# Interleaving the next slice's weight preparation with the current slice's products in the final gate stage

A Trainium2 kernel in Tile, reviewed for correctness before it was run.

## The reference

~~~python
import jax, jax.numpy as jnp
from jax import lax
import numpy as np
D_MODEL = 1024
BATCH = 1
SEQ = 1024
DEPTH = 1
DEC_BATCH = 8
DEC_SEQ = 8
PAST_LEN = 512
PAGE_SIZE = 128
HEAD_DIM = 64
RW_DIM = D_MODEL // 4
RW_HEADS = RW_DIM // HEAD_DIM
W_LORA = 64
A_LORA = 64
G_LORA = 128
RW_PROJ = 3 * RW_DIM + W_LORA + A_LORA + G_LORA
CONV_DIM = D_MODEL // 4
CONV_GROUPS = CONV_DIM // HEAD_DIM
CONV_K = 3
SB_DIM = D_MODEL // 2
SB_HEADS = SB_DIM // HEAD_DIM
SB_BIAS_INIT = -8.0
MIX_DIM = RW_DIM + CONV_DIM + SB_DIM
IN_COLS = RW_PROJ + 3 * CONV_DIM + 3 * SB_DIM
D_FF = 4 * D_MODEL
PLE_DIM = 256
Q_BLOCK = 128
RMS_EPS = 1e-6
GN_EPS = 64e-5
kernel_name = 'hybrid_rwkv7_shortconv_stickbreak_step'
def rmsnorm(x, g):
    xf = x.astype(jnp.float32)
    y = xf * lax.rsqrt(jnp.mean(xf * xf, axis=-1, keepdims=True) + RMS_EPS)
    return (y * g).astype(x.dtype)
def wkv7_scan(r, decay, k, v, a_vec, b_vec, s0):
    def step(s, inp):
        r_t, w_t, k_t, v_t, a_t, b_t = inp
        sa = jnp.einsum('bhvk,bhk->bhv', s, a_t)
        s = (s * w_t[:, :, None, :] + sa[..., None] * b_t[:, :, None, :]
             + v_t[..., None] * k_t[:, :, None, :])
        y = jnp.einsum('bhvk,bhk->bhv', s, r_t)
        return s, y
    xs = tuple(jnp.moveaxis(t, 1, 0) for t in (r, decay, k, v, a_vec, b_vec))
    s_final, ys = lax.scan(step, s0, xs)
    return jnp.moveaxis(ys, 0, 1), s_final
def rwkv7_mixer(proj, prev_row, s0, lw):
    B, T, _ = proj.shape
    f32 = jnp.float32
    proj = proj.astype(f32)
    prev = jnp.concatenate([prev_row.astype(f32)[:, None], proj[:, :-1]], axis=1)
    xs = proj + (prev - proj) * lw['mu_shift']
    cuts = [RW_DIM, 2 * RW_DIM, 3 * RW_DIM, 3 * RW_DIM + W_LORA, 3 * RW_DIM + W_LORA + A_LORA]
    r, k, v, dw, da, dg = jnp.split(xs, cuts, axis=-1)
    w_log = -jax.nn.softplus(-(lw['w0'] + jnp.tanh(dw) @ lw['w2'])) - 0.5
    decay = jnp.exp(-jnp.exp(w_log))
    a = jax.nn.sigmoid(lw['a0'] + da @ lw['a2'])
    g = jax.nn.sigmoid(dg) @ lw['g2']
    hs = lambda t: t.reshape(B, T, RW_HEADS, HEAD_DIM)
    kk = hs(k * lw['k_k'])
    kk = kk * lax.rsqrt(jnp.sum(kk * kk, axis=-1, keepdims=True) + 1e-12)
    k = k * (1.0 + (a - 1.0) * lw['k_a'])
    rh, kh, vh, ah = hs(r), hs(k), hs(v), hs(a)
    y, s_fin = wkv7_scan(rh, hs(decay), kh, vh, -kk, kk * ah, s0.astype(f32))
    mu = jnp.mean(y, axis=-1, keepdims=True)
    var = jnp.mean(jnp.square(y - mu), axis=-1, keepdims=True)
    yn = ((y - mu) * lax.rsqrt(var + GN_EPS)).reshape(B, T, RW_DIM) * lw['gn_w'] + lw['gn_b']
    bonus = jnp.sum(rh * kh * lw['r_k'], axis=-1, keepdims=True) * vh
    out = (yn + bonus.reshape(B, T, RW_DIM)) * g
    return out, s_fin, proj[:, -1]
def short_conv_mixer(pb, pc, px, conv_prev, conv_w):
    T = px.shape[1]
    u = pc * px
    ext = jnp.concatenate([conv_prev.astype(u.dtype), u], axis=1)
    y = conv_w[0] * ext[:, 0:T]
    for j in range(1, CONV_K):
        y = y + conv_w[j] * ext[:, j:j + T]
    return pb * y, ext[:, -(CONV_K - 1):]
def stick_breaking(q, k, v, past_len, bias):
    B, T, H, d = q.shape
    S = k.shape[1]
    qb = Q_BLOCK if T % Q_BLOCK == 0 else T
    nb = T // qb
    scale = d ** -0.5
    kf = k.astype(jnp.float32)
    vf = v.astype(jnp.float32)
    bias_f = bias.astype(jnp.float32)[None, :, None, None]
    k_pos = jnp.arange(S)
    q_blocks = jnp.moveaxis(q.reshape(B, nb, qb, H, d), 1, 0)
    q_pos_blocks = (past_len + jnp.arange(T)).reshape(nb, qb)
    def block(args):
        q_blk, q_pos = args
        z = jnp.einsum('bqhd,bkhd->bhqk', q_blk.astype(jnp.float32), kf) * scale + bias_f
        mask = k_pos[None, :] < q_pos[:, None]
        log_beta = jnp.where(mask, jax.nn.log_sigmoid(z), -jnp.inf)
        log_keep = jnp.where(mask, jax.nn.log_sigmoid(-z), 0.0)
        later = lax.cumsum(log_keep, axis=3, reverse=True) - log_keep
        wts = jnp.exp(log_beta + later)
        return jnp.einsum('bhqk,bkhd->bqhd', wts, vf)
    out = lax.map(block, (q_blocks, q_pos_blocks))
    return jnp.moveaxis(out, 0, 1).reshape(B, T, H, d).astype(q.dtype)
def decoder_layer(x, p, past_len, shift_prev, wkv_prev, conv_prev, k_past, v_past, lw):
    B, T, _ = x.shape
    h = rmsnorm(x, lw['g_mix'])
    proj = h @ lw['w_in']
    p_rw, p_cv, p_sb = jnp.split(proj, [RW_PROJ, RW_PROJ + 3 * CONV_DIM], axis=-1)
    o_rw, wkv_new, shift_new = rwkv7_mixer(p_rw, shift_prev, wkv_prev, lw)
    cb, cc, cx = jnp.split(p_cv, 3, axis=-1)
    o_cv, conv_new = short_conv_mixer(cb, cc, cx, conv_prev, lw['conv_w'])
    q, k, v = [t.reshape(B, T, SB_HEADS, HEAD_DIM) for t in jnp.split(p_sb, 3, axis=-1)]
    q = rmsnorm(q, lw['q_gain'])
    k = rmsnorm(k, lw['k_gain'])
    if k_past is None:
        k_all, v_all = k, v
    else:
        k_all = jnp.concatenate([k_past.astype(k.dtype), k], axis=1)
        v_all = jnp.concatenate([v_past.astype(v.dtype), v], axis=1)
    o_sb = stick_breaking(q, k_all, v_all, past_len, lw['sb_bias']).reshape(B, T, SB_DIM)
    mixed = jnp.concatenate([o_rw.astype(x.dtype), o_cv.astype(x.dtype), o_sb.astype(x.dtype)], axis=-1)
    x = x + mixed @ lw['w_out']
    h2 = rmsnorm(x, lw['g_mlp'])
    x = x + jnp.square(jax.nn.relu(h2 @ lw['w_up'])) @ lw['w_down']
    gate = jax.nn.sigmoid(rmsnorm(x, lw['g_ple']) @ lw['w_ple_gate'])
    x = x + gate * (p @ lw['w_ple_proj'])
    return (x, k, v, wkv_new.astype(wkv_prev.dtype), shift_new.astype(shift_prev.dtype),
            conv_new.astype(conv_prev.dtype))
def gather_past(cache_l, page_table):
    pages = cache_l[page_table]
    b, n, ps, hh, d = pages.shape
    return pages.reshape(b, n * ps, hh, d)
def run_trunk(x, p, past_len, shift, wkv, conv, cache_k, cache_v, page_table, params):
    ks, vs, wkvs, shifts, convs = [], [], [], [], []
    for l in range(DEPTH):
        lw = {name: arr[l] for name, arr in params.items()}
        if cache_k is None:
            k_past, v_past = None, None
        else:
            k_past = gather_past(cache_k[l], page_table)
            v_past = gather_past(cache_v[l], page_table)
        x, k_new, v_new, wkv_new, shift_new, conv_new = decoder_layer(
            x, p[l], past_len, shift[l], wkv[l], conv[l], k_past, v_past, lw)
        ks.append(k_new)
        vs.append(v_new)
        wkvs.append(wkv_new)
        shifts.append(shift_new)
        convs.append(conv_new)
    return (x, jnp.stack(ks), jnp.stack(vs), jnp.stack(wkvs), jnp.stack(shifts), jnp.stack(convs))
def setup_inputs(seed: int = 0) -> dict:
    key = jax.random.key(seed)
    keys = iter(jax.random.split(key, 48))
    f32 = jnp.float32
    def nrm(shape, scale=1.0):
        return jax.random.normal(next(keys), shape, f32) * scale
    n_pages = PAST_LEN // PAGE_SIZE
    n_phys = (DEC_BATCH * n_pages * 5) // 4
    page_table = jax.random.permutation(next(keys), n_phys)[:DEC_BATCH * n_pages]
    page_table = page_table.reshape(DEC_BATCH, n_pages).astype(jnp.int32)
    return {
        'x_prompt': nrm((BATCH, SEQ, D_MODEL)),
        'x_sample': nrm((DEC_BATCH, DEC_SEQ, D_MODEL)),
        'cache_k': nrm((DEPTH, n_phys, PAGE_SIZE, SB_HEADS, HEAD_DIM)),
        'cache_v': nrm((DEPTH, n_phys, PAGE_SIZE, SB_HEADS, HEAD_DIM)),
        'state_wkv': nrm((DEPTH, DEC_BATCH, RW_HEADS, HEAD_DIM, HEAD_DIM), 0.5),
        'state_shift': nrm((DEPTH, DEC_BATCH, RW_PROJ)),
        'state_conv': nrm((DEPTH, DEC_BATCH, CONV_K - 1, CONV_DIM)),
        'page_table': page_table,
        'p_prompt': nrm((DEPTH, BATCH, SEQ, PLE_DIM)),
        'p_sample': nrm((DEPTH, DEC_BATCH, DEC_SEQ, PLE_DIM)),
        'g_mix': 1.0 + nrm((DEPTH, D_MODEL), 0.1),
        'w_in': nrm((DEPTH, D_MODEL, IN_COLS), D_MODEL ** -0.5),
        'mu_shift': jax.random.uniform(next(keys), (DEPTH, RW_PROJ), f32, 0.0, 1.0),
        'w0': nrm((DEPTH, RW_DIM), 0.5) - 1.0,
        'w2': nrm((DEPTH, W_LORA, RW_DIM), 0.5 * W_LORA ** -0.5),
        'a0': nrm((DEPTH, RW_DIM), 0.5),
        'a2': nrm((DEPTH, A_LORA, RW_DIM), A_LORA ** -0.5),
        'g2': nrm((DEPTH, G_LORA, RW_DIM), G_LORA ** -0.5),
        'k_k': 1.0 + nrm((DEPTH, RW_DIM), 0.1),
        'k_a': 1.0 + nrm((DEPTH, RW_DIM), 0.1),
        'r_k': nrm((DEPTH, RW_HEADS, HEAD_DIM), 0.1),
        'gn_w': 1.0 + nrm((DEPTH, RW_DIM), 0.1),
        'gn_b': nrm((DEPTH, RW_DIM), 0.01),
        'conv_w': nrm((DEPTH, CONV_K, CONV_DIM), CONV_K ** -0.5),
        'q_gain': 1.0 + nrm((DEPTH, HEAD_DIM), 0.1),
        'k_gain': 1.0 + nrm((DEPTH, HEAD_DIM), 0.1),
        'sb_bias': SB_BIAS_INIT + nrm((DEPTH, SB_HEADS), 0.1),
        'w_out': nrm((DEPTH, MIX_DIM, D_MODEL), MIX_DIM ** -0.5),
        'g_mlp': 1.0 + nrm((DEPTH, D_MODEL), 0.1),
        'w_up': nrm((DEPTH, D_MODEL, D_FF), D_MODEL ** -0.5),
        'w_down': nrm((DEPTH, D_FF, D_MODEL), D_FF ** -0.5),
        'g_ple': 1.0 + nrm((DEPTH, D_MODEL), 0.1),
        'w_ple_gate': nrm((DEPTH, D_MODEL, D_MODEL), D_MODEL ** -0.5),
        'w_ple_proj': nrm((DEPTH, PLE_DIM, D_MODEL), PLE_DIM ** -0.5),
    }
def reference(x_prompt, x_sample, cache_k, cache_v, state_wkv, state_shift, state_conv, page_table,
              p_prompt, p_sample, g_mix, w_in, mu_shift, w0, w2, a0, a2, g2, k_k, k_a, r_k,
              gn_w, gn_b, conv_w, q_gain, k_gain, sb_bias, w_out, g_mlp, w_up, w_down, g_ple,
              w_ple_gate, w_ple_proj):
    params = dict(g_mix=g_mix, w_in=w_in, mu_shift=mu_shift, w0=w0, w2=w2, a0=a0, a2=a2, g2=g2,
                  k_k=k_k, k_a=k_a, r_k=r_k, gn_w=gn_w, gn_b=gn_b, conv_w=conv_w,
                  q_gain=q_gain, k_gain=k_gain, sb_bias=sb_bias, w_out=w_out, g_mlp=g_mlp,
                  w_up=w_up, w_down=w_down, g_ple=g_ple, w_ple_gate=w_ple_gate,
                  w_ple_proj=w_ple_proj)
    dt = x_prompt.dtype
    shift0 = jnp.zeros((DEPTH, BATCH, RW_PROJ), dt)
    wkv0 = jnp.zeros((DEPTH, BATCH, RW_HEADS, HEAD_DIM, HEAD_DIM), dt)
    conv0 = jnp.zeros((DEPTH, BATCH, CONV_K - 1, CONV_DIM), dt)
    (y_prompt, k_prompt, v_prompt, wkv_prompt, shift_prompt, conv_prompt) = run_trunk(
        x_prompt, p_prompt, 0, shift0, wkv0, conv0, None, None, None, params)
    (y_sample, k_sample, v_sample, wkv_sample, shift_sample, conv_sample) = run_trunk(
        x_sample, p_sample, PAST_LEN, state_shift, state_wkv, state_conv,
        cache_k, cache_v, page_table, params)
    return (y_prompt, y_sample, k_prompt, v_prompt, wkv_prompt, shift_prompt, conv_prompt,
            k_sample, v_sample, wkv_sample, shift_sample, conv_sample)
_drawn_inputs = setup_inputs
def setup_inputs(seed=0):
    import zlib
    import numpy as np
    out = dict(_drawn_inputs(seed))
    spreads = {}
    factors = {'cache_k': 6.051,
     'cache_v': 4.938,
     'gn_b': 23.275,
     'q_gain': 8.0,
     'sb_bias': 8.0,
     'g_ple': 4.864}
    for name, (base, spread) in spreads.items():
        noise = np.random.default_rng([zlib.crc32(name.encode()), seed]).standard_normal(out[name].shape)
        drawn = base * np.exp(spread * noise) if base else spread * noise
        out[name] = __import__('jax').numpy.asarray(drawn.astype(out[name].dtype))
    for name, factor in factors.items():
        out[name] = (out[name] * factor).astype(out[name].dtype)
    return out
~~~

## The kernel before

This version passed the check below.

Parts that the change does not touch are left out, as marked.

~~~python
import itertools
import math
from contextlib import ExitStack
import concourse.bass as bass
import concourse.tile as tile
from concourse import mybir
from concourse._compat import with_exitstack
from concourse.masks import make_identity
import concourse._compat as _compat
def _warn_once_fixed(msg, *args, **kwargs):
    kwargs.pop("level", None)
_compat.warn_once_per_call_stack = _warn_once_fixed
_compat.log.warn_once_per_call_stack = _warn_once_fixed
bass.log.warn_once_per_call_stack = _warn_once_fixed
F32 = mybir.dt.float32
F32R = mybir.dt.float32r
I32 = mybir.dt.int32
AF = mybir.ActivationFunctionType
ALU = mybir.AluOpType
AX = mybir.AxisListType
PSUM = bass.MemoryType.PSUM
DRAM = bass.MemoryType.DRAM
D = 1024
NP = 1024
NB = 8
NJ = 8
NS = NB * NJ
T = NP + NS
CH = ((0, 384), (384, 384), (768, 320))
C0 = math.exp(-0.5)
RMS_EPS = 1e-6
GN_EPS = 64e-5
PAGES = 4
NA = 15
AA = 2
CA = (5, 4)
AB_ = 2
@with_exitstack
def hybrid_step(ctx: ExitStack, tc: tile.TileContext, I, O):
    nc = tc.nc
    V, S, G, PE, SP = nc.vector, nc.scalar, nc.gpsimd, nc.tensor, nc.sync
# ... lines 42 to 48 left out
    consts = ctx.enter_context(tc.tile_pool(name="consts", bufs=1))
    dram = ctx.enter_context(tc.tile_pool(name="dram", bufs=1, space=DRAM))
    psum = ctx.enter_context(tc.tile_pool(name="psum", bufs=1, space=PSUM))
    def banks(*ids):
        turn = itertools.cycle(ids)
        def take():
            i = next(turn)
            return psum.tile([128, 512], F32, name=f"b{i}", bufs=1)
# ... lines 57 to 63 left out
    def bigs(pool, name):
        return [pool.tile([128, 4, T], F32R, name=f"{name}{g}", tag="big", bufs=4) for g in range(2)]
    ar_s = dram.tile([3, 2, 128, T], F32, name="ar_s")
    bk_s = dram.tile([2, 2, 128, T], F32, name="bk_s")
    bon_s = dram.tile([2, 128, T], F32, name="bon_s")
    g_s = dram.tile([2, 128, T], F32, name="g_s")
    stk_s = dram.tile([2, 8, 2, 64, NP], F32, name="stk_s")
    v_s = dram.tile([8, 8, 128, 128], F32, name="v_s")
    new_s = [dram.tile([NS, 512], F32, name=f"new{n}") for n in range(3)]
    l_s = dram.tile([16, 4, 64, 64], F32, name="l_s"), dram.tile([1, 4, 64, 64], F32, name="l_s1")
    t_s = dram.tile([2, 16, 4, 2, 32, 32], F32, name="t_s"), dram.tile([4, 1, 4, 2, 16, 16], F32, name="t_s1")
    mix_s = dram.tile([8, 128, T], F32, name="mix_s")
    xp_in = I["x_prompt"][0]
    xs_in = I["x_sample"].rearrange("b j d -> (b j) d")
    hpool = tc.alloc_tile_pool(name="hT", bufs=1)
    hT = bigs(hpool, "h_hi"), bigs(hpool, "h_lo")
    wpool = tc.alloc_tile_pool(name="w_in", bufs=1, reuse_waits="tile")
    rp = tc.alloc_tile_pool(name="rw", bufs=1, reuse_waits="tile")
    km = tc.alloc_tile_pool(name="wkv_masks", bufs=1, side="right", reuse_waits="tile")
    xpool = tc.alloc_tile_pool(name="x", bufs=1, side="right", reuse_waits="tile")
    def x_tile(i):
        r = 128 if i < 8 else NS
        xt = xpool.tile([128, D], F32, name="xt", bufs=4)
# ... lines 87 to 89 left out
    gbc = xpool.tile([128, D], F32, name="gbc")
# ... lines 91 to 93 left out
    ident = consts.tile([128, 128], F32)
    make_identity(nc, ident)
    ident_r = consts.tile([128, 128], F32R)
    G.tensor_copy(ident_r, ident)
    bones = consts.tile([128, 128], F32)
# ... lines 99 to 101 left out
    onesq = consts.tile([128, 128], F32)
    G.memset(onesq, 1.0)
    eps_rms = consts.tile([128, 1], F32)
    G.memset(eps_rms, RMS_EPS)
    eps_kk = consts.tile([128, 1], F32)
    G.memset(eps_kk, 1e-12)
    eps_gn = consts.tile([128, 1], F32)
# ... lines 109 to 111 left out
    pcs = consts.tile([128, 2, 24], F32)
    class Weights:
        def __init__(self, pool):
            self.pool = pool
        def load(self, src, nk=8, ncol=256, tag="w", sub=None):
            wh = self.pool.tile([128, nk * ncol], F32R, name="wh", tag=tag + "h", bufs=2)
            wl = self.pool.tile([128, nk * ncol], F32R, name="wl", tag=tag + "l", bufs=2)
            wh3, wl3 = (w[:, :nk * ncol].rearrange("p (k c) -> p k c", k=nk) for w in (wh, wl))
            step = max(1, 1024 // ncol)
            for k0 in range(0, nk, step):
                n = min(step, nk - k0)
                raw = self.pool.tile([128, 1024], F32, name="wr", bufs=2)
# ... lines 124 to 139 left out
    W = Weights(wpool)
# ... lines 141 to 143 left out
    for i in range(9):
# ... lines 145 to 149 left out
        st = xpool.tile([128, 2], F32, name="st", bufs=5)
        h = xpool.tile([128, D], F32, name="h", bufs=3)
        S.activation(h[:r], xt[:r], AF.Square, accum_out=st[:r, 0:1])
        S.activation(st[:r, 1:2], st[:r, 0:1], AF.Sqrt, bias=eps_rms[:r], scale=1.0 / D)
        rs = xpool.tile([128, 1], F32, name="rs", bufs=5)
# ... lines 155 to 168 left out
    prow = consts.tile([nrows, 128], F32)
# ... lines 170 to 176 left out
    par = consts.tile([128, nrows], F32)
# ... lines 178 to 180 left out
    om = consts.tile([128, 10], F32)
    V.tensor_scalar(om[:, 0:8], par[:, col["mu_shift"]:col["mu_shift"] + 8], -1.0, 1.0, op0=ALU.mult, op1=ALU.add)
    V.tensor_scalar(om[:, 8:10], par[:, col["k_a"]:col["k_a"] + 2], -1.0, 1.0, op0=ALU.mult, op1=ALU.add)
    mfull = km.tile([128, 2, 2, 64], F32, name="mfull")
# ... lines 185 to 198 left out
    lvl = km.tile([128, 64], F32, name="lvl")
# ... lines 200 to 202 left out
    id128 = km.tile([128, 64], F32, name="id128")
    for s in range(2):
        G.tensor_copy(id128[64 * s:64 * s + 64, :], ident[64 * s:64 * s + 64, 64 * s:64 * s + 64])
    bp = tc.alloc_tile_pool(name="wkv_base", bufs=1, side="right", reuse_waits="tile")
    def wkv_products(j, am, bm):
        for c0 in (0, 8, 16):
# ... lines 209 to 215 left out
            LT = bp.tile([128, 8, 64], F32, name="LT", bufs=2)
# ... lines 217 to 221 left out
    def wkv_base(pool, nc_, BS, l_s, t_s, tags=("Z", "X", "Q"), bufs=(1, 1, 1)):
        na = 64 // BS
        np_ = nc_ * 4
        P_ = slice(0, na * np_)
        Z = pool.tile([128, BS, BS], F32, name="base_Z", tag=tags[0], bufs=bufs[0])
        X = pool.tile([128, 2, BS, BS], F32, name="base_X", tag=tags[1], bufs=bufs[1])
        Q = pool.tile([128, BS * BS // 4], F32, name="base_Q", tag=tags[2], bufs=bufs[2])
# ... lines 229 to 242 left out
    LW = NP + 2 + NB * (NJ + 2)
    def pe_tile(name, dtype=F32):
        return rp.tile([128, LW], dtype, name=name, tag="pe", bufs=12)
# ... lines 246 to 253 left out
    shT = rp.tile([128, 8, NB], F32, name="shT")
# ... lines 255 to 260 left out
    reset = rp.tile([128, T], F32, name="reset")
# ... lines 262 to 264 left out
    last = rp.tile([9, 1024], F32, name="last")
    def rw_tile(w, m, ct):
# ... lines 267 to 271 left out
        for t0, n in CH:
# ... lines 273 to 281 left out
            if np_ < n:
                x3 = xs[:, NP:T].rearrange("p (b j) -> p b j", j=NJ)
                V.scalar_tensor_tensor(x3, rs3[:, :, 0:8], P1("mu_shift", ct), x3, op0=ALU.mult, op1=ALU.add)
        pt = tr()
        PE.transpose(pt[:9, :128], raw[:, NP:NP + 81:9], ident)
# ... lines 287 to 318 left out
    for j in range(2):
        t_ = slice(0, T)
        kx = rw_tile(W.load(w_in[:, 256 + 128 * j:384 + 128 * j], ncol=128), 0, 2 + j)
        kn = pe_tile("kn")
        S.activation(kn[:, t_], kx[:, t_], AF.Square, scale=P1("k_k", j))
# ... lines 324 to 327 left out
        rk = rp.tile([128, 9, 2], F32, name="rk", bufs=2)
# ... lines 329 to 331 left out
        for a in range(2):
            rb = pe_tile("rb", F32R)
            rbs.append((rb, rp.tile([128, 2, 64], F32R, name=f"rb8{a}")))
# ... lines 335 to 351 left out
        cum = pe_tile("cum")
        V.tensor_tensor_scan(cum[:, t_], reset, sg[j][:, t_], 0.0, op0=ALU.mult, op1=ALU.add)
        pm = sg[j]
        G.tensor_sub(pm[:, t_], cum[:, t_], pm[:, t_])
# ... lines 356 to 364 left out
        if j:
            wkv_base(bp, 16, 32, l_s[0], t_s[0])
        V.tensor_scalar(aa[j][:, t_], aa[j][:, t_], P1("k_a", j), om[:, 8 + j:9 + j], op0=ALU.mult, op1=ALU.add)
        with tc.issue_after(last_l.ins):
            V.tensor_mul(kx[:, t_], kx[:, t_], aa[j][:, t_])
# ... lines 370 to 373 left out
        G.tensor_copy(pcs[:, j, 16:24], cum[:, NP + NJ - 1:T:NJ])
        rx = rw_tile(W.load(w_in[:, 128 * j:128 * j + 128], ncol=128), 0, j)
        V.tensor_mul(cum[:, t_], rx[:, t_], cum[:, t_])
        SP.dma_start(ar_s[0, j], cum[:, t_])
        V.scalar_tensor_tensor(rx[:, t_], rx[:, t_], P1("r_k", j), kx[:, t_], op0=ALU.mult, op1=ALU.mult)
        vx = rw_tile(W.load(w_in[:, 512 + 128 * j:640 + 128 * j], ncol=128), 0, 4 + j)
        SP.dma_start(ar_s[2, j], vx[:, t_])
        for t0, n in CH:
# ... lines 382 to 388 left out
    sbp = tc.alloc_tile_pool(name="sb", bufs=1, reuse_waits="tile")
# ... lines 390 to 395 left out
    def wkv_local(cs, res, local, sample=False):
        ne = len(cs)
        E = range(ne)
        P_ = slice(0, 64 * ne)
# ... lines 400 to 403 left out
        ar = kp.tile([128, ne, 2, 3, 64], F32, name="ar", bufs=1 if sample else 3)
        bk = kp.tile([128, ne, 2, 2, 64], F32, name="bk", bufs=1 if sample else 3)
        TT = kp.tile([128, 4, 2, 64], F32, name="TT", bufs=1 if sample else 3)
# ... lines 407 to 416 left out
        BS = 16 if sample else 32
# ... lines 418 to 423 left out
        AB = kp.tile([128, ne, 4, 192], F32, name="AB", bufs=1 if sample else 3)
        mk = mfull[:, 1 if sample else 0].rearrange("p a t -> p (a t)")[:, None, None, :].to_broadcast([128, ne, 2, 128])
        for both in ((0,), (1,)) if sample else ((0, 1),):
# ... lines 427 to 434 left out
            for s in both:
                V.tensor_mul(AB[:, 0:ne, s:4:2, 64:192], p4s[s][:, 0:ne], mk)
        yield
        pn = local()
        for e in E:
# ... lines 440 to 443 left out
        UV = kp.tile([128, ne, 4, 64], F32, name="UV", bufs=1 if sample else 3)
# ... lines 445 to 450 left out
        S.copy(UV[:, 0:ne], pn[:, 0:256 * ne].rearrange("p (e h c) -> p e h c", e=ne, h=4))
        yield
        px = local()
        for h in range(4):
            for e in E:
                PE.matmul(h4(px)[es(e), h, :], AB[ks(e), e, h, 128:192], UV[ks(e), e, h, :], start=True, stop=True)
        X = kp.tile([128, 4, 64], F32, name="X", bufs=1 if sample else 2)
        S.copy(X[P_], h4(px)[P_])
        if not sample:
            LM = kp.tile([128, 4, 64], F32, name="LM", bufs=1 if sample else 2)
            for e in E:
                V.tensor_mul(LM[es(e)], AB[es(e), e, :, 128:192], lvl[es(e), None, :].to_broadcast([64, 4, 64]))
            yield
            py = local()
            for h in range(4):
                for e in E:
                    PE.matmul(h4(py)[es(e), h, :], LM[es(e), h, :], TT[es(e), h, 1, :], start=True, stop=True)
            Y1 = kp.tile([128, 4, 64], F32, name="Y1", bufs=1 if sample else 2)
            S.copy(Y1, h4(py))
            yield
            pd = local()
            for h in range(4):
                for e in E:
                    PE.matmul(h4(pd)[es(e), h, :], Y1[es(e), h, :], TT[es(e), h, 0, :], start=True, stop=True)
            V.tensor_add(TT[:, :, 0], h4(pd), TT[:, :, 0])
            yield
        else:
            yield
        psv = local()
        p4 = h4(psv, 512)
# ... lines 481 to 487 left out
        Wm = kp.tile([128, 4, 64], F32, name="Wm", bufs=1 if sample else 2)
        V.tensor_copy(Wm[P_], p4[P_, :, 64:128])
        yield
        Rm = kp.tile([128, ne, 2, 64], F32, name="Rm", bufs=1 if sample else 3)
        FT = kp.tile([128, ne, 2, 64], F32, name="FT", bufs=1 if sample else 3)
# ... lines 493 to 503 left out
    def wkv_out(c0, n, Yg, chain):
        N = 2 * n
        t_ = slice(c0, c0 + n)
        gt = kp.tile([128, 2, n], F32, name="gt", bufs=1)
        SP.dma_start(gt[:, :, :n], g_s[:, :, t_].rearrange("j p t -> p j t"))
        bt = kp.tile([128, 2, n], F32, name="bt", bufs=1)
# ... lines 510 to 512 left out
        yc = kp.tile([128, 2, n], F32, name="yc", bufs=2)
        yv = yc[:, :, :n]
        V.scalar_tensor_tensor(yv, j2(pm, N), -1.0 / 64, Yg, op0=ALU.mult, op1=ALU.add)
        yield
        sq = kp.tile([128, 2, n], F32, name="sqy", bufs=1)
        sv = sq[:, :, :n]
# ... lines 519 to 521 left out
        S.activation(sv, j2(pv, N), AF.Sqrt, bias=eps_gn, scale=1.0 / 64)
        yield
        V.reciprocal(sv, sv)
        V.tensor_mul(yv, yv, sv)
        for j in range(2):
            V.tensor_scalar(yv[:, j], yv[:, j], P1("gn_w", j), P1("gn_b", j), op0=ALU.mult, op1=ALU.add)
        G.tensor_add(yv, yv, bt[:, :, :n])
        G.tensor_mul(yv, yv, gt[:, :, :n])
        SP.dma_start(mix_s[0:2, :, t_].rearrange("j p t -> p j t"), yv)
    state = [None]
    def wkv_chain(c, AB, UV, Wm, Rm, FT):
# ... lines 533 to 539 left out
        PG = kp.tile([128, 2, 2, 64], F32, name="PG", bufs=2)
        V.tensor_mul(PG, g4, pcs[:, :, c:c + 2].rearrange("p j e -> p e j")[:, :, :, None].to_broadcast([128, 2, 2, 64]))
        yield
        for e in range(2):
            St = state[0]
# ... lines 545 to 556 left out
            Sn = kp.tile([128, 2, 64], F32, name="St", bufs=3)
            for j in range(2):
                V.scalar_tensor_tensor(Sn[:, j, :], j2(pf)[:, j, :], pcs[:, j, c + e:c + e + 1], PG[:, e, j, :],
                                       op0=ALU.mult, op1=ALU.add)
            state[0] = Sn
            yield
        Yg = kp.tile([128, 2, 128], F32, name="Yg", bufs=2)
        S.copy(Yg.rearrange("p j (e t) -> p e j t", e=2), p4)
        yield
        yield from wkv_out(c * 64, 128, Yg, chain)
    def run(*gens):
        gens = list(gens)
        while gens:
            for g in list(gens):
                if next(g, gens) is gens:
                    gens.remove(g)
    def wkv_prompt_chunks():
        ready = {}
        def locals_(pairs, bank, wait):
            for _ in range(wait):
                yield
            for c in pairs:
                res = []
                yield from wkv_local((c, c + 1), res, bank)
                ready[c] = res
        def chains():
            for c in range(0, 16, 2):
                while c not in ready:
                    yield
                yield from wkv_chain(c, *ready.pop(c))
        steps = chains()
        both = banks(3, 4)
        run(locals_(range(0, 16, 4), both, 0), locals_(range(2, 16, 4), both, 5), steps, steps)
        St = state[0]
# ... lines 591 to 593 left out
        ot = kp.tile([128, 2, 64], F32, name="St", bufs=3)
# ... lines 595 to 597 left out
    def wkv_sample_chunk(bank):
        sp = kp
        wkv_base(kp, 1, 16, l_s[1], t_s[1], ("um", "GS", "um"), (2, 1, 2))
        bm = sp.tile([128, NB, 64], F32, name="bm")
# ... lines 602 to 609 left out
        S0 = sp.tile([128, 2, NB, 64], F32, name="S0")
        for j in range(2):
            pt = bank()
            s_in = sp.tile([128, NB, 64], F32, name="s_in", tag="um", bufs=2)
            for s in range(2):
# ... lines 615 to 620 left out
        res = []
        run(wkv_local((16,), res, bank, True))
        AB, UV, Wm, Rm, _ = res
        Yg = kp.tile([128, 2, 64], F32, name="Yg")
        py = bank()
        for j in range(2):
            for h in (2 * j, 2 * j + 1):
# ... lines 628 to 633 left out
        S.copy(Yg, j2(py))
        run(wkv_out(NP, 64, Yg, bank))
        for j in range(2):
            pg, pf = bank(), bank()
            ums = []
            for h in (2 * j, 2 * j + 1):
                um = sp.tile([128, NB, 64], F32, name="um", tag="um", bufs=2)
# ... lines 641 to 644 left out
            for h in (2 * j, 2 * j + 1):
                bmk = sp.tile([64, NB, 64], F32, name="bmk", bufs=1)
                V.tensor_mul(bmk, AB[0:64, 0, h, None, 0:64].to_broadcast([64, NB, 64]), bm[0:64])
                PE.matmul(pf[hp(h), :], Wm[0:64, h, :], bmk.rearrange("p b k -> p (b k)"), start=True, stop=True)
            FT = sp.tile([128, NB, 64], F32, name="FTs", tag="um", bufs=2)
            V.tensor_add(FT, pf.rearrange("p (b k) -> p b k", b=NB), id128[:, None, :].to_broadcast([128, NB, 64]))
            GS = sp.tile([128, NB, 64], F32, name="GS", bufs=1)
            S.copy(GS.rearrange("p b k -> p (b k)"), pg)
            pn = bank()
            for b in range(NB):
                for s in range(2):
# ... lines 656 to 658 left out
            V.tensor_mul(GS, GS, pcs[:, j, 16:24, None].to_broadcast([128, NB, 64]))
            po = bank()
            for b in range(NB):
                for s in range(2):
                    hs = slice(64 * s, 64 * s + 64)
                    PE.matmul(po[hs, b * 64:b * 64 + 64], GS[hs, b, :], ident[hs, hs], start=True, stop=True)
            so = sp.tile([128, NB, 64], F32, name="so", tag="um", bufs=2)
# ... lines 666 to 669 left out
    kp = tc.alloc_tile_pool(name="wkv", bufs=1, side="right", reuse_waits="tile")
    wkv_prompt_chunks()
    kp.release()
    kp = tc.alloc_tile_pool(name="wkv_s", bufs=1, side="right", reuse_waits="tile")
    ap = tc.alloc_tile_pool(name="att_a", bufs=1, side="right", reuse_waits="tile")
    SB0 = 1792
    gains = sbp.tile([128, 2, 64], F32, name="gains")
    gainT = sbp.tile([128, 2], F32, name="gainT")
# ... lines 678 to 686 left out
    def project(hf, n, w, i0):
# ... lines 688 to 697 left out
        nat = sbp.tile([128, 2, 256], F32, name="nat", bufs=5)
# ... lines 699 to 702 left out
        if n < 2:
            sq = sbp.tile([128, 512], F32, name="sq", bufs=1)
            S.square(sq[:, :256 * ni], ps)
            ss = sbp.tile([128, 8], F32, name="ss", bufs=3)
# ... lines 707 to 711 left out
    def keep(hf, n, i0, nat):
# ... lines 713 to 715 left out
        if n == 1 or n == 0 and i0 == 8:
            out = sbp.tile([128, 2, 256], F32, name="kg", bufs=2)
# ... lines 718 to 727 left out
        if n == 2 and i0 < 8:
            for i in range(2):
                src = nat[:, i].rearrange("p (h d) -> p h d", h=4)
                spl = sbp.tile([128, 4, 128], F32R, name="spl", tag="st", bufs=4)
# ... lines 732 to 734 left out
    def stack(hf, n, i0, nat):
# ... lines 736 to 742 left out
        hl = [sbp.tile([128, 512], F32R, name=f"st{e}", tag="st", bufs=4) for e in "hl"]
# ... lines 744 to 751 left out
    for hf in range(2):
        for n in range(3):
            w = W.load(w_in[:, SB0 + 512 * n + 256 * hf:SB0 + 512 * n + 256 * hf + 256])
            for i0 in range(0, 9, 2):
                nat, last = project(hf, n, w, i0)
# ... lines 757 to 765 left out
    def attention(ap, q0, q1, zbank, wbank, obank, AHEAD):
        bias = ap.tile([128, 2, 8], F32, name="bias")
# ... lines 768 to 771 left out
        def prep(h):
            stk = []
            for name, n, r0 in (("k", 1, 0), ("q", 0, 256 * q0), ("x", 0, 256 * q0)):
                r = slice(r0, 256 * q1)
                o = ap.tile([128, 256 * q1 - r0], F32R, name=f"stk_{name}", bufs=2)
# ... lines 777 to 782 left out
            vs = ap.tile([128, 2 * q1, 128], F32R, name="vs", bufs=2)
# ... lines 784 to 786 left out
        def weights(h, qb):
            kk, qa, qx, _ = heads[h]
            for i in (2 * qb, 2 * qb + 1):
                L = 128 * (i + 1)
                q = slice(i * 128 - 256 * q0, i * 128 + 128 - 256 * q0)
                beta = ap.tile([128, 256 * q1], F32, name="beta", bufs=2 * AHEAD + 2)
                keep = ap.tile([128, 256 * q1 + 1], F32, name="keep", bufs=3 if q0 else 2)
# ... lines 794 to 809 left out
        def values(h, qb):
# ... lines 811 to 815 left out
            for g in range(qb + 1):
                pw = wbank()
                wh = ap.tile([128, 2, 256], F32R, name="wth", bufs=2)
                wl = ap.tile([128, 2, 256], F32R, name="wtl", bufs=2)
# ... lines 820 to 836 left out
            o32 = ap.tile([128, 256], F32, name="o32", bufs=2)
# ... lines 838 to 842 left out
        for n in range(len(units) + AHEAD):
# ... lines 844 to 847 left out
            if n >= AHEAD:
                values(*units[n - AHEAD])
            yield
    cv = tc.alloc_tile_pool(name="cv", bufs=1, reuse_waits="tile")
    gemm_cv = banks(0, 1)
    def convolution():
        cst = cv.tile([16, 256], F32, name="cst")
        SP.dma_start(cst, I["state_conv"][0].rearrange("b i c -> (b i) c"))
        CV0 = 1024
        cc, ue, yu = [], [], []
        w = W.load(w_in[:, CV0 + 256:CV0 + 512])
        for j in range(2):
            t = cv.tile([128, LW], F32, name="cc", bufs=2)
            cc.append(t)
            for t0, n in CH:
                ps = gemm_cv()
                gemm_t(ps, w, j, hT, t0, n)
                S.copy(t[:, t0:t0 + n], ps[:, :n])
                yield
        w = W.load(w_in[:, CV0 + 512:CV0 + 768])
        for j in range(2):
            u = cv.tile([128, LW], F32, name="ue", bufs=2)
# ... lines 870 to 875 left out
            for t0, n in CH:
# ... lines 877 to 880 left out
                if np_ < n:
                    V.tensor_mul(us3[:, :, 2:], ps[:, np_:n].rearrange("p (b j) -> p b j", j=NJ),
                                 cc[j][:, NP:T].rearrange("p (b j) -> p b j", j=NJ))
                yield
            pt = gemm_cv()
            for i in range(2):
                PE.transpose(pt[:9, i * 128:i * 128 + 128], u[:, NP + i:NP + i + 81:10], ident)
            cl = cv.tile([9, 2, 128], F32, name="cl", bufs=2)
# ... lines 889 to 893 left out
            V.scalar_tensor_tensor(y[:, 0:LW - 2], u[:, 1:LW - 1], P1("conv_w", 2 + j), y[:, 0:LW - 2],
                                   op0=ALU.mult, op1=ALU.add)
            V.scalar_tensor_tensor(y[:, 0:LW - 2], u[:, 0:LW - 2], P1("conv_w", j), y[:, 0:LW - 2],
                                   op0=ALU.mult, op1=ALU.add)
        w = W.load(w_in[:, CV0:CV0 + 256])
        for j in range(2):
            y = cc[j]
            for t0, n in CH:
# ... lines 902 to 905 left out
                if np_ < n:
                    y3 = ue[j][:, 0:NS].rearrange("p (b j) -> p b j", j=NJ)
                    V.tensor_mul(y3, ps[:, np_:n].rearrange("p (b j) -> p b j", j=NJ),
                                 y[:, NP + 2:NP + 2 + NB * 10].rearrange("p (b j) -> p b j", j=10)[:, :, 0:NJ])
                yield
            SP.dma_start(mix_s[2 + j][:, 0:NP], y[:, 0:NP])
            SP.dma_start(mix_s[2 + j][:, NP:T], ue[j][:, 0:NS])
    wkv_sample_chunk(banks(2))
    conv, att = convolution(), attention(ap, 0, 2, banks(3, 4), banks(5, 6), banks(7), AA)
    run(*[conv] * CA[0], *[att] * CA[1])
    cv.release()
    wpool.release()
    hpool.release()
    wpool = tc.alloc_tile_pool(name="w_mlp", bufs=1, reuse_waits="tile")
    xpa = tc.alloc_tile_pool(name="x_a", bufs=1, reuse_waits="tile")
    hpa = tc.alloc_tile_pool(name="h_a", bufs=1, reuse_waits="tile")
    wka = tc.alloc_tile_pool(name="work_a", bufs=1, reuse_waits="tile")
# ... lines 923 to 931 left out
    def raw_weights(src, k0, kp, c0, nc_):
        raw = wpool.tile([128, 1024], F32, name="wr", bufs=2)
# ... lines 934 to 936 left out
    def split_piece(src, sub=None, pool=None, tag="w", bufs=10):
        hl = [(pool or wpool).tile([128, 512], F32R, name=f"{tag}{e}", bufs=bufs) for e in "hl"]
# ... lines 939 to 941 left out
        return hl
    def load(src, nk, ncol, sub=None):
        w = Pieces(nk)
        kp, cp = w.kp, w.cp
        for c0 in range(0, ncol, 2 * cp):
            n = min(2 * cp, ncol - c0)
            for k0 in range(0, nk, kp):
                r3 = raw_weights(src, k0, kp, c0, n)
                for c in range(0, n, cp):
                    w.hl[k0 // kp, (c0 + c) // cp] = split_piece(r3[:, :, c:c + cp], sub)
        return w
    def gemm_p(ps, w, m, x, t0, n, nk=8):
# ... lines 954 to 959 left out
    W_ = PAGES * 128 + NS
# ... lines 961 to 963 left out
    def page_rows(pool):
        idx = pool.tile([128, 32], I32, name="idx")
        pti = pool.tile([128, 32], I32, name="pti")
        src = I["page_table"]
        SP.dma_start(pti, bass.AP(tensor=src.tensor, offset=src.offset, ap=[[0, 128], [1, 32]]))
        io = pool.tile([128, 32], I32, name="io")
# ... lines 970 to 972 left out
        def page(pool, name, rows_, b, n, bufs):
            t = pool.tile([128, 512], F32, name=name, bufs=bufs)
# ... lines 975 to 979 left out
    def row_constants(pool):
        qi = pool.tile([128, 1], I32, name="qi")
        G.iota(qi, pattern=[[0, 1]], base=0, channel_multiplier=1)
        def bits(mask, scale):
            i = pool.tile([128, 1], I32, name="qm_i", bufs=2)
            V.tensor_scalar(i, qi, mask, None, op0=ALU.bitwise_and)
            t = pool.tile([128, 1], F32, name=f"bits{mask}")
# ... lines 987 to 992 left out
        hi = pool.tile([128, 1], F32, name="hi")
        V.tensor_add(hi, lo, qm)
        V.tensor_add(head, head, pair)
        kj = pool.tile([128, 4, 8], F32, name="kj")
        G.iota(kj, pattern=[[32, 4], [1, 8]], base=0, channel_multiplier=0, allow_small_or_imprecise_dtypes=True)
        ej = pool.tile([128, 16], F32, name="ej")
        G.iota(ej, pattern=[[1, 16]], base=0, channel_multiplier=0, allow_small_or_imprecise_dtypes=True)
        before = pool.tile([128, 2, 16], F32, name="before")
# ... lines 1001 to 1003 left out
        neg = pool.tile([128, 4, NS], F32, name="neg")
        G.memset(neg, -1.0e30)
        for bp in range(4):
            V.tensor_scalar(neg[:, bp, 16 * bp:16 * bp + 16], before[:, 0], 1.0e30, -1.0e30, op0=ALU.mult, op1=ALU.add)
        own = pool.tile([128, 4], F32, name="own")
        V.tensor_scalar(own, ej[:, 0:4], pick, None, op0=ALU.is_equal)
        same = pool.tile([128, 32], F32, name="same")
        V.tensor_scalar(same, kj.rearrange("p r q -> p (r q)"), rq, None, op0=ALU.is_equal)
        db = pool.tile([128, 2], F32, name="db")
        biases = pool.tile([128, 2, 8], F32, name="biases")
# ... lines 1014 to 1020 left out
    def decode():
        nat = []
        for n in range(3):
            t = dp.tile([64, 4, 128], F32, name=f"d{n}")
# ... lines 1025 to 1027 left out
        Qb = dp.tile([128, 4, NB, 32], F32, name="Qb")
        G.memset(Qb, 0.0)
        kT = dp.tile([128, 4, NS], F32, name="kT")
# ... lines 1031 to 1050 left out
        o32 = dp.tile([128, 4, NS], F32, name="do32")
        for bp in range(4):
            kts = []
            for s in range(2):
                b = 2 * bp + s
                KT = dp.tile([128, 4, 512], F32, name="KT", bufs=3)
# ... lines 1057 to 1065 left out
            beta = dp.tile([128, W_], F32, name="dbeta", bufs=2)
            keep = dp.tile([128, W_ + 1], F32, name="dkeep", bufs=2)
# ... lines 1068 to 1074 left out
            wT = dp.tile([128, 5, 128], F32, name="wT", bufs=2)
# ... lines 1076 to 1082 left out
            po = pdc()
            behind = fetched[0].ins
            for e in range(2):
                for n in range(PAGES + 1):
                    if n < PAGES:
                        with tc.issue_after(behind):
                            vp = page(dp, "vpg", vrows, 2 * bp + e, n, 4)
                    else:
# ... lines 1091 to 1095 left out
            ow = dp.tile([128, 4, 64], F32, name="ow", bufs=2)
# ... lines 1097 to 1104 left out
    class Part:
        def __init__(self, xpool, pool, hpool, t0, n, chunks):
            self.pool, self.hpool, self.t0, self.n, self.chunks = pool, hpool, t0, n, chunks
            self.x = xpool.tile([128, 8, n], F32, name="x")
            self.ntmp, self.nbig = 4, n
            self.tiles = range(t0 // 128, -(-(t0 + n) // 128))
        def big(self, name):
            return [[self.hpool.tile([128, 4, self.nbig], F32R, name=f"{name}{e}{g}", tag="big", bufs=4)[:, :, :self.n]
                     for g in range(2)] for e in "hl"]
        def act(self, name, dtype):
            return self.pool.tile([128, 2, self.n], dtype, name=name, tag="act", bufs=4)
        def tmp(self, name):
            return self.pool.tile([128, 512], F32, name=name, tag="tmp", bufs=self.ntmp)
        def load_mix(self, ms):
# ... lines 1119 to 1121 left out
            for m in ms:
# ... lines 1123 to 1126 left out
                V.tensor_sub(lo, t, f(hi))
        def load_x(self, bank):
            t0 = self.t0
            for i in self.tiles:
                r = 128 if i < 8 else NS
                for g in range(2):
                    xt = self.tmp("xr")
                    c = slice(g * 512, g * 512 + 512)
                    SP.dma_start(xt[:r], xp_in[i * 128:i * 128 + 128, c] if i < 8 else xs_in[:, c])
                    pt = bank().rearrange("p (k t) -> p k t", k=4)
                    for k in range(4):
                        PE.transpose(pt[:, k, :r], xt[:r, k * 128:k * 128 + 128], ident[:r, :r])
                    S.copy(self.x[:, 4 * g:4 * g + 4, i * 128 - t0:i * 128 - t0 + r], pt[:, :, :r])
        def norm(self, gain, bank, wide=False, pool=False):
            self.h = self.big("n")
            for m in range(8):
# ... lines 1143 to 1150 left out
                V.scalar_tensor_tensor(lo, self.x[:, m], P1(gain, m), f(hi), op0=ALU.mult, op1=ALU.subtract)
            self.rms(bank, wide)
        def rms(self, bank, wide=False):
            sums, sq = self.act("sums", F32), [self.act("sq", F32) for _ in range(2)]
# ... lines 1155 to 1160 left out
            self.rb = self.pool.tile([128, self.n], F32, name="rb", bufs=1)
            if not wide:
                n, ni = self.n, len(self.tiles)
                ps = bank()
                for i in range(ni):
                    e = min(n, 128 * i + 128)
                    PE.matmul(ps[:, i:i + 1], sums[:, 0, e - 128:e], onesq[:, 0:1], start=True, stop=True)
                rs = self.pool.tile([128, ni], F32, name="rs", bufs=2)
                S.activation(rs, ps[:, :ni], AF.Sqrt, bias=eps_rms, scale=1.0 / D)
                V.reciprocal(rs, rs)
                for t0 in range(0, n, 512):
                    r = min(512, n - t0)
                    ps = bank()
                    for i in range(t0 // 128, -(-(t0 + r) // 128)):
                        c = min(128, n - 128 * i)
# ... lines 1176 to 1178 left out
            else:
                for t0, n in self.chunks:
                    ps = bank()
                    PE.matmul(ps[:, :n], onesq, sums[:, 0, t0:t0 + n], start=True, stop=True)
                    S.activation(self.rb[:, t0:t0 + n], ps[:, :n], AF.Sqrt, bias=eps_rms, scale=1.0 / D)
                    V.reciprocal(self.rb[:, t0:t0 + n], self.rb[:, t0:t0 + n])
        def operands(self, gain, ids, pool, bufs, direct=False):
            n = self.n // 2
            out = {}
            for i in ids:
                t = pool.tile([128, 4, 2 * n], F32R, name=f"op{i}", tag="big", bufs=bufs)
# ... lines 1190 to 1218 left out
    w_up, w_down = I["w_up"][0], I["w_down"][0]
    def out_proj(p, k0=0, nk=8, bank=acc, order=None):
        nm = 16 // nk
        x = [h[k0 // 4:] for h in p.h]
        for m0 in order or range(0, 8, nm):
            w = load(w_out[k0 * 128:(k0 + nk) * 128, m0 * 128:(m0 + nm) * 128], nk, nm * 128)
            for m in range(m0, m0 + nm):
                for t0, n in p.chunks:
                    ps = bank()
                    gemm_p(ps, w, m - m0, x, t0, n, nk=nk)
                    V.tensor_add(p.x[:, m, t0:t0 + n], ps[:, :n], p.x[:, m, t0:t0 + n])
    def up(p, fb):
        w = load(w_up[:, fb * 256:fb * 256 + 256], 8, 256)
        ah, al = p.act("ah", F32R), p.act("al", F32R)
        for m in range(2):
# ... lines 1234 to 1249 left out
        V.tensor_sub(s_[2], a[0, 0], a[1, 0])
        V.tensor_sub(s_[3], a[0, 1], s_[1])
        return {2: s_[1], 3: s_[2], 1: s_[0], 11: a[0, 0], 12: a[0, 1], 4: s_[3], 22: a[1, 1]}
    def seven(w, ops, n, bank, held, add, out):
        def product(i, j):
            o = bank()[:, :n]
            wh, wl = (t.rearrange("p (k c) -> p k c", k=4) for t in w[i])
            x = ops[j]
            for k in range(4):
                PE.matmul(o, wh[:, k], x[:, 0, k], start=k == 0, stop=False)
                PE.matmul(o, wh[:, k], x[:, 1, k], start=False, stop=False)
                PE.matmul(o, wl[:, k], x[:, 0, k], start=False, stop=k == 3)
            return o
        q6, q7, q5 = product(2, 2), product(3, 3), product(1, 1)
        p1 = held("p1")
        S.copy(p1, product(11, 11))
        u2 = add("u2", q6, p1)
        u3 = add("u3", q7, u2)
        v = add("v", q5, u2)
        out(1, 1, add("c", q5, u3))
        out(0, 0, add("c", product(12, 21), p1))
        out(0, 1, add("c", product(4, 22), v))
        out(1, 0, add("c", product(22, 4), u3))
    def up7(p, fb, ops, pool):
        t = block_sums(w_up, fb * 256, [pool.tile([128, 512], F32, name=f"s{i}") for i in range(4)])
        w = {i: split_piece(t[i], pool=pool, tag="ws", bufs=4) if i < 11 else split_piece(t[i]) for i in t}
        n = p.n // 2
        ah, al = p.act("ah", F32R), p.act("al", F32R)
# ... lines 1278 to 1283 left out
        def held(name):
            return pool.tile([128, n], F32, name=name)
        def add(name, c, t):
            r = p.tmp("c")[:, :n] if name == "c" else held(name)
            V.tensor_add(r, c, t)
            return r
        seven(w, ops, n, up_bank, held, add, out)
        last_up[:] = ends
        return p, fb, ah, al
    def down(p, fb, ah, al, bank=acc, sub=V):
        w = load(w_down[fb * 256:fb * 256 + 256, :], 2, 1024, sub=sub)
        for m in range(8):
            for t0, n in p.chunks:
                ps = bank()
                gemm_p(ps, w, m, ([ah], [al]), t0, n, nk=2)
                V.tensor_add(p.x[:, m, t0:t0 + n], ps[:, :n], p.x[:, m, t0:t0 + n])
    w_out = I["w_out"][0]
    A = Part(xpa, wka, hpa, 0, 512, ((0, 512),))
# ... lines 1302 to 1308 left out
    pre = tc.alloc_tile_pool(name="pages", bufs=1, side="right", reuse_waits="tile")
# ... lines 1310 to 1312 left out
    ap = tc.alloc_tile_pool(name="att_b", bufs=1, side="right", reuse_waits="tile")
    run(attention(ap, 2, 4, banks(3, 4), banks(5, 6), banks(7), AB_))
    ap.release()
    dp = tc.alloc_tile_pool(name="dec", bufs=1, side="right", reuse_waits="tile")
# ... lines 1317 to 1319 left out
    mpb = tc.alloc_tile_pool(name="mlp_b", bufs=1, side="right", reuse_waits="tile")
    B = Part(mpb, mpb, mpb, 512, 576, ((0, 288), (288, 288)))
# ... lines 1322 to 1331 left out
    down(*before)
    B.rms(banks(6, 7))
    ops = B.operands("g_mlp", (2, 3, 1, 4), mpb, 4)
    before, u = u, up(A, NA)
    down(*before, sub=G)
# ... lines 1337 to 1339 left out
    hpb = tc.alloc_tile_pool(name="h_b", bufs=1, reuse_waits="tile")
    ops.update(B.operands("g_mlp", (11, 21, 22), hpb, 3))
    up_bank, down_bank = banks(0, 1, 2, 3, 4), banks(5, 6, 7)
    u = up7(B, 0, ops, hpb)
    for fb in range(1, 16):
        u, before = up7(B, fb, ops, hpb), u
        down(*before, bank=down_bank)
    hpb.release()
    A.pool = A.hpool = wka = tc.alloc_tile_pool(name="ple_a", bufs=1, reuse_waits="tile")
    A.ntmp, A.nbig = 2, B.n
    pp_in, ps_in = I["p_prompt"][0, 0], I["p_sample"][0].rearrange("b j d -> (b j) d")
    wg_, wp_ = I["w_ple_gate"][0], I["w_ple_proj"][0]
    yp = y_prompt[0]
    ys = y_sample.rearrange("b j d -> (b j) d")
    def ple_inputs(p):
        p.p = [[p.act(f"p{e}", F32R)] for e in "hl"]
        for i in p.tiles:
# ... lines 1357 to 1365 left out
            V.tensor_sub(p.p[1][0][:, :, dst], p3, f(p.p[0][0][:, :, dst]))
    def gated(p, w2_, m2, m, t0, n, gate):
        pp = pproj()
        gemm_p(pp, w2_, m2, p.p, t0, n, nk=2)
        g = p.tmp("g")[:, :n]
        V.tensor_mul(g, gate, p.rb[:, t0:t0 + n])
# ... lines 1372 to 1374 left out
    def store(p, m):
# ... lines 1376 to 1382 left out
        if p is B:
# ... lines 1384 to 1387 left out
            SP.dma_start(ys[:, c], yt[:NS, :128])
    def gate(p, sl):
        w = load(wg_[:, sl * 256:sl * 256 + 256], 8, 256)
        w2_ = load(wp_[:, sl * 256:sl * 256 + 256], 2, 256)
        for m2 in range(2):
            for t0, n in p.chunks:
                ps = acc()
                gemm_p(ps, w, m2, p.h, t0, n)
                gated(p, w2_, m2, 2 * sl + m2, t0, n, ps[:, :n])
            store(p, 2 * sl + m2)
    def gate7(p, sl, ops):
        n = p.n // 2
        s_ = [A.act("s", F32) for _ in range(2)]
        t = block_sums(wg_, sl * 256, [s_[i // 2][:, i % 2] for i in range(4)])
        w = {i: split_piece(t[i]) for i in t}
        w2_ = load(wp_[:, sl * 256:sl * 256 + 256], 2, 256)
        u = [A.act("u", F32) for _ in range(2)]
        names = ("p1", "u2", "u3", "v")
        def held(name):
            i = names.index(name)
            return u[i // 2][:, i % 2, :n]
        def add(name, c, t):
            r = p.tmp("c")[:, :n] if name == "c" else held(name)
            V.tensor_add(r, c, t)
            return r
        def out(m2, e, c):
            gated(p, w2_, m2, 2 * sl + m2, e * n, n, c)
            if (m2, e) == (0, 1):
                store(p, 2 * sl)
        seven(w, ops, n, banks(0, 1, 2, 7), held, add, out)
        store(p, 2 * sl + 1)
    down(*u, bank=down_bank)
    with tc.issue_after(last_up[0].ins), tc.issue_after(last_up[1].ins):
        A.norm("g_ple", banks(0, 1), pool=True)
    ple_inputs(A)
    gate(A, 0)
    ops = B.operands("g_ple", (2, 3, 1, 4), mpb, 4)
    B.rms(banks(3, 4))
    gate(A, 1)
    ple_inputs(B)
    gate(A, 2)
    gate(A, 3)
    ops.update(B.operands("g_ple", (11, 21, 22), wka, 4, direct=True))
    for sl in range(4):
        gate7(B, sl, ops)
    mpb.release()
    wka.release()
    xpa.release()
    wpool.release()
_INS = ["x_prompt", "x_sample", "cache_k", "cache_v", "state_wkv", "state_shift", "state_conv", "page_table",
# ... lines 1438 to 1440 left out
_OUTS = [(1, 1024, 1024), (8, 8, 1024), (1, 1, 1024, 8, 64), (1, 1, 1024, 8, 64), (1, 1, 4, 64, 64), (1, 1, 1024),
         (1, 1, 2, 256), (1, 8, 8, 8, 64), (1, 8, 8, 8, 64), (1, 8, 4, 64, 64), (1, 8, 1024), (1, 8, 2, 256)]
def kernel(**inputs):
# ... lines 1444 to 1448 left out
    for name in _INS:
        a = np.ascontiguousarray(inputs[name])
        arrays[f"in_{name}"] = a
        ins[name] = nc.dram_tensor(f"in_{name}", a.shape, mybir.dt.from_np(a.dtype), kind="ExternalInput").ap()
    outs = [nc.dram_tensor(f"out_{i}", s, F32, kind="ExternalOutput").ap() for i, s in enumerate(_OUTS)]
# ... lines 1454 to 1458 left out
~~~

## The change

The last stage multiplies part B by the gate weights in four column slices, each as seven block products. Until now a slice's block sums, its seven high/low splits and its projection weights were all written in the code before its first product. The change moves that preparation into a generator, `gate7_weights`, which `seven` advances by one step after each product. The weights of slice `sl + 1` are thus prepared piece by piece while slice `sl` multiplies, and only slice 0 is prepared up front.

~~~diff
--- before.py
+++ after.py
@@ -1249,17 +1249,19 @@
         V.tensor_sub(s_[1], s_[0], a[0, 0])
         V.tensor_sub(s_[2], a[0, 0], a[1, 0])
         V.tensor_sub(s_[3], a[0, 1], s_[1])
         return {2: s_[1], 3: s_[2], 1: s_[0], 11: a[0, 0], 12: a[0, 1], 4: s_[3], 22: a[1, 1]}
-    def seven(w, ops, n, bank, held, add, out):
+    def seven(w, ops, n, bank, held, add, out, behind=()):
+        behind = iter(behind)
         def product(i, j):
             o = bank()[:, :n]
             wh, wl = (t.rearrange("p (k c) -> p k c", k=4) for t in w[i])
             x = ops[j]
             for k in range(4):
                 PE.matmul(o, wh[:, k], x[:, 0, k], start=k == 0, stop=False)
                 PE.matmul(o, wh[:, k], x[:, 1, k], start=False, stop=False)
                 PE.matmul(o, wl[:, k], x[:, 0, k], start=False, stop=k == 3)
+            next(behind, None)
             return o
         q6, q7, q5 = product(2, 2), product(3, 3), product(1, 1)
         p1 = held("p1")
         S.copy(p1, product(11, 11))
@@ -1394,14 +1396,18 @@
                 ps = acc()
                 gemm_p(ps, w, m2, p.h, t0, n)
                 gated(p, w2_, m2, 2 * sl + m2, t0, n, ps[:, :n])
             store(p, 2 * sl + m2)
-    def gate7(p, sl, ops):
-        n = p.n // 2
+    def gate7_weights(sl, w):
         s_ = [A.act("s", F32) for _ in range(2)]
         t = block_sums(wg_, sl * 256, [s_[i // 2][:, i % 2] for i in range(4)])
-        w = {i: split_piece(t[i]) for i in t}
-        w2_ = load(wp_[:, sl * 256:sl * 256 + 256], 2, 256)
+        for i in t:
+            w[i] = split_piece(t[i])
+            if i == 22:
+                w["p"] = load(wp_[:, sl * 256:sl * 256 + 256], 2, 256)
+            yield
+    def gate7(p, sl, ops, w, behind):
+        n = p.n // 2
         u = [A.act("u", F32) for _ in range(2)]
         names = ("p1", "u2", "u3", "v")
         def held(name):
             i = names.index(name)
@@ -1410,12 +1416,12 @@
             r = p.tmp("c")[:, :n] if name == "c" else held(name)
             V.tensor_add(r, c, t)
             return r
         def out(m2, e, c):
-            gated(p, w2_, m2, 2 * sl + m2, e * n, n, c)
+            gated(p, w["p"], m2, 2 * sl + m2, e * n, n, c)
             if (m2, e) == (0, 1):
                 store(p, 2 * sl)
-        seven(w, ops, n, banks(0, 1, 2, 7), held, add, out)
+        seven(w, ops, n, banks(0, 1, 2, 7), held, add, out, behind)
         store(p, 2 * sl + 1)
     down(*u, bank=down_bank)
     with tc.issue_after(last_up[0].ins), tc.issue_after(last_up[1].ins):
         A.norm("g_ple", banks(0, 1), pool=True)
@@ -1427,10 +1433,15 @@
     ple_inputs(B)
     gate(A, 2)
     gate(A, 3)
     ops.update(B.operands("g_ple", (11, 21, 22), wka, 4, direct=True))
+    w = {}
+    for _ in gate7_weights(0, w):
+        pass
     for sl in range(4):
-        gate7(B, sl, ops)
+        after = {}
+        gate7(B, sl, ops, w, gate7_weights(sl + 1, after) if sl < 3 else ())
+        w = after
     mpb.release()
     wka.release()
     xpa.release()
     wpool.release()
~~~

## The check

The check is the build for the chip, then a run in the instruction-level simulator with its race detector on. The run must end, and the outputs must be finite and agree with the reference within bounds. The ways it can end:

A. it passes
B. a data race: two accesses to the same memory (SBUF, PSUM or DRAM) that nothing orders, a PSUM bank conflict among them
C. a semaphore race: a wait that different increments can meet, or an increment or clear that is not ordered with a wait and can change what the wait sees
D. deadlock or hang: instructions wait on each other for ever, whether the build finds the cycle, the simulator stops, or the run times out
E. NaN or inf turns up in an output or on the way
F. wrong values: finite, but they differ from the reference by more than the check allows
G. a read of memory that was never written or still holds another tile's data, or an access out of bounds
H. the build refuses the kernel: no space, an operand or instruction that the hardware rules do not allow, or a check of the builder such as low-precision accumulation
I. the chip stops the program with an error

## The review, before the run

Arithmetic, banks and DMA sources are unchanged. What moves is the order in which instructions are written, and so how long each tile stays live. The risk is slot liveness: a tile first written while every slot of its tag holds a tile with a use still to come.

**Steps against products.** `seven` calls `product` seven times, in the order 2, 3, 1, 11, 12, 4, 22. `block_sums` returns its keys in that same order. The first `next(behind, None)` runs `block_sums` and splits piece 2. The seventh splits 22 and runs `w["p"] = load(...)` before its yield. Seven steps therefore fill all eight entries of `after`, so slice `sl + 1` finds every key. The generator is never exhausted, which is harmless. `up7` passes no `behind`, so its calls hit the default. The last slice gets `()`.

**Tags `wh`/`wl`, 10 slots each.** A slice makes 7 split pieces plus one for `wp_` (2 × 256 = 512 columns). After product k, the current slice still needs 7−k pieces and `p`, and the next slice has k, so 8 are live. After step seven there are the old `p`, seven new pieces and the new `p`: 9. In strict rotation, next piece j (from 0) takes the slot of current piece j−2. That piece's last matmul is already written when the split is. Across slices, pieces 0 and 1 of slice 2 take the slots of slice 0's `22` and `p`, and both are finished by then. It fits.

**Tag `wr`, 2 slots.** The raw gate blocks now stay live longer, because `t[11]`, `t[12]` and `t[22]` are views of them. A 1024-column buffer holds four k-tiles of 256 columns, so two buffers cover the slice. The load of `wp_` needs a third `wr` tile. It is guarded by `if i == 22`, and 22 is the last key, so both raw tiles are past their last read. Nothing else in `gate7`'s visible code loads weights in between. The next `block_sums` is written after that load.

**Tag `act` of A, 4 slots; the tightest place.** First writes run s0, s0, s1, s1, u0, u0, s2, s2, u1, u1. The `s1` pair is written after product (2,2), before `S.copy(p1, ...)` writes `u0`. While slice 0 multiplies, `s1` and `u0` need at most 4. `s0` ended with the splits done up front, so `u0` can have its slots. At slice 1, `s2` finds `s1` finished, since its last reader is the split of 4 at the sixth step. `u0` ended with the final `add("c", ..., u3)`. A's two `p` tiles ended with `gate(A, 3)`. B's `p` tiles come from `mpb`.

The order of `tile()` calls differs (u0 before s1). Slots follow first writes, and either order fits. Liveness fits in program order and each tag keeps its first-write order, so reordering other ready work cannot close a cycle.

**Late reads of `s_`.** Each `s_[i]` has its own half-tile. Nothing rewrites it after `block_sums`, so delayed splits see the same values.

**Old `p` weights.** `out` reads `w["p"]` of the current dictionary. The new one goes into `after`, and `w = after` runs only once `gate7` returns.

**PSUM.** Banks (0, 1, 2, 7) turn as before: q6, q7, q5 and p1 take them, then 12, 4 and 22 take 0, 1 and 2. Splits use no bank. Each group still starts with `start=k == 0`.

**Space and numerics.** There is no new tag or larger tile, and the same operands go through the same operations in the same accumulation order.

**Synchronisation.** There are no manual semaphores here; Tile derives every wait from the tile accesses.

Least trust: the `act` tag, full at 4 of 4 if the `s1` and `u0` pairs are both counted whole. A hidden A-side `act` tile in `block_sums`, `gated` or `store` would add to that count. `block_sums` takes its outputs as arguments, and the visible parts of `gated` and `store` use none.

Chances: A 94%, B 1%, C 0.5%, D 2.5%, E 0.3%, F 0.7%, G 0.5%, H 0.4%, I 0.1%.

Forecast: A.

## The result

The version passed the check.

## An earlier try

An earlier version of this change deadlocked:

~~~text
DeadlockException: Deadlock detected!
Tile wr_18860 (needed by I-18861, InstDMACopy from kernel.py::935) is waiting for a slot of tag 'wr' (without tag= or offset=, a tile's tag is its name) of pool 'w_mlp' (bufs=2); all of that tag's slots are held by wr_18848, wr_18850.
If the tiles on a line above must be live at the same time, raise bufs= for their tag or give some of them another tag.
  line 1465, in kernel: with tile.TileContext(nc, schedule_with_timeline_sim=True) as tc:
~~~

From that version to this one:

~~~diff
--- before.py
+++ after.py
@@ -1396,19 +1396,19 @@
                 ps = acc()
                 gemm_p(ps, w, m2, p.h, t0, n)
                 gated(p, w2_, m2, 2 * sl + m2, t0, n, ps[:, :n])
             store(p, 2 * sl + m2)
     def gate7_weights(sl, w):
         s_ = [A.act("s", F32) for _ in range(2)]
         t = block_sums(wg_, sl * 256, [s_[i // 2][:, i % 2] for i in range(4)])
         for i in t:
             w[i] = split_piece(t[i])
-            if i == 2:
+            if i == 22:
                 w["p"] = load(wp_[:, sl * 256:sl * 256 + 256], 2, 256)
             yield
     def gate7(p, sl, ops, w, behind):
         n = p.n // 2
         u = [A.act("u", F32) for _ in range(2)]
         names = ("p1", "u2", "u3", "v")
         def held(name):
             i = names.index(name)
             return u[i // 2][:, i % 2, :n]
~~~

## Why

The earlier try and this version differ in one line, `if i == 2:` against `if i == 22:`, so that line decides between deadlock and pass. It places the `wp_` load among the seven splits of a slice.

**Tag `wr`, two slots.** `block_sums` needs two raw tiles for a slice. By its return line, keys 11, 12 and 22 are `a[0, 0]`, `a[0, 1]` and `a[1, 1]`. These are the raw blocks themselves, while keys 2, 3, 1 and 4 are sums held in `s_`. The blocks 11 and 22 differ in both indices, so however the raw tiles are cut between them, both tiles are read until the later splits.

In the earlier try the code order was: the two raw tiles are written; piece 2 is split; `load(wp_...)` asks for a third `wr` tile; only afterwards are 3, 1, 11, 12, 4 and 22 split. The message fits this: wr_18860 waits, and wr_18848 and wr_18850 hold all slots. The waiter comes after the holders in code order, and the readers that would free the holders come after the waiter.

Running the later splits early could not free the slots. `load` writes its own `wh` and `wl` through `split_piece`, under the same pool and tags as the seven pieces. Tiles of one tag are first written in code order, so the `wh` of piece 3 must follow the `wh` of the projection weights. Those need the third raw tile, that tile needs the remaining splits that read one of the two holders, and these stand behind the projection weights in `wh` order. This last link is read from the code; the message names only `wr`.

With `if i == 22`, all seven splits are written first. The third raw tile then waits only for readers that come earlier in code order. This is also the order of the version before the change, which passed.

**Steps and keys.** `next(behind, None)` stands after the matmuls of each product, and there are seven products and seven keys. The last step includes the load, so `after` is complete before `w = after`. With fewer steps than keys, the next `gate7` would meet a missing key while the kernel is built (not run).

**Tags `wh` and `wl`, ten slots.** The peak is nine: seven new pieces, the new projection piece and the old one, which `gated(p, w["p"], ...)` reads until the end of `out(1, 0, ...)`. Splitting a piece before the product that ends its predecessor's use would cost a slot more at a time.

**Tag `act` of A, four slots.** The next slice's two `s` tiles and the current two `u` tiles need at most four slots. They fit because the current slice's own `s` tiles were fully split beforehand. Preparing two further slices at the same time would add two more `s` tiles (not run).

**Values.** `out` reads the dictionary of its own slice, and the new one goes into `after`. Reusing one dictionary would have replaced `w["p"]` at the seventh step, before the `gated` call of `out(1, 0, ...)` that still needs the old one (not run); each of the seven pieces would be replaced only after its product. The products keep their order and operands, and the banks (0, 1, 2, 7) turn as before.

**Not settled.** The printed message ties its tiles to no slice. The wait is already present in the up-front preparation of slice 0. No run used fewer slots for `act`, `wh` or `wl`, so their margins rest on counting and on this pass. No timing is shown, so the gain is unknown.

## On a chip

The pass shows order and values only. The page "TensorE: Matmul & The Clock Gate" of the Trainium skill says the array drops to half clock after an idle window of about 3.4 µs, but whether the interleaving removes such gaps here is shown by nothing above, and no run on a chip is shown.

## The review in hindsight

The forecast was right. The deciding step was in the `wr` paragraph: "It is guarded by `if i == 22`, and 22 is the last key, so both raw tiles are past their last read." It saw that 11, 12 and 22 are views of the raw tiles and that the load needs a third one. That is the condition the earlier try broke.

The ranking left one thing out. The review named "the `act` tag, full at 4 of 4" as the place of least trust, yet `wr` was full, at 2 of 2, and its safety hung on the position of one load. That is where the earlier try deadlocked. The review also did not say what an earlier load would do. It had counted the projection piece among the `wh` and `wl` tiles; from that it follows that later splits cannot overtake a blocked load, a step the review did not write down.

## What to carry to other kernels

When preparation is cut into steps and interleaved with other work, list for each tag which tiles are still read by later steps, counting views of a raw buffer as reads of it. A load that needs a slot of a full tag must, unless its `bufs` is raised or some of the tiles are given another tag, be written after the last reader of a tile that holds one where that reader would otherwise stand behind the load, as in the `wh` order of the earlier try; here a single load placed six splits earlier was the difference between deadlock and pass. Check also whether the blocked load writes tiles of a tag that the freeing readers write too, since first writes of one tag keep code order.
